# A change to a kernel

A Trainium2 kernel in Tile. Each change is traced through the code before it is run; then its result is given, and at the end why.

## The inputs

From the reference program:

~~~python
D_MODEL = 1024
BATCH = 1
SEQ = 512
DEPTH = 2
A_HEADS = 8
HEAD_DIM = 64
A_WIDTH = A_HEADS * HEAD_DIM
IDX_HEADS = 4
IDX_DIM = 64
TOPK_MAX = 256
Q_BLOCK = 128
ATTN_SCALE = HEAD_DIM ** -0.5
IDX_SCALE = (IDX_DIM ** -0.5) * (IDX_HEADS ** -0.5)
ROPE_THETA = 500000.0
ROT_DIM = HEAD_DIM // 4
B_HEADS = 4
B_DK = 32
B_DV = 64
B_KWIDTH = B_HEADS * B_DK
B_VWIDTH = B_HEADS * B_DV
GATE_RANK = 16
GATE_TAU = 16.0
CHUNK = 64
POOL_WINDOWS = (2, 4, 8, 16)
C_GROUPS = 4
C_GROUP_DIM = 64
C_WIDTH = C_GROUPS * C_GROUP_DIM
MIX_WIDTH = A_WIDTH + B_VWIDTH + C_WIDTH
SPLIT_SIZES = (
    A_WIDTH, A_WIDTH, A_WIDTH,
    IDX_HEADS * IDX_DIM, IDX_DIM, IDX_HEADS,
    B_KWIDTH, B_KWIDTH, B_VWIDTH, B_VWIDTH,
    GATE_RANK,
    C_WIDTH,
)
IN_WIDTH = sum(SPLIT_SIZES)
D_FF = 2816
CONV_WIDTH = 3
EPS = 1e-6
DEPTH_2 = 4
GRID_W = 64
CTX_LEN = 256
N_MIXERS = 3
MIX_WIDTH_2 = D_MODEL
A_HEADS_2 = 16
A_KV_HEADS = 4
A_GROUP = A_HEADS_2 // A_KV_HEADS
WIN_H = 8
WIN_W = 16
def setup_inputs(seed=0):
    out = dict(first_inputs(seed))
    for name, value in second_inputs(seed + 1).items():
        if name != "x":
            out[name + "_2"] = value
    return out
def setup_inputs(seed=0):
    import zlib
    import numpy as np
    out = dict(_drawn_inputs(seed))
    spreads = {}
    factors = {'b_gate': 8.0,
     'gla_norm_g': 5.83,
     'conv_b': 6.623,
     'final_norm_g': 2.865,
     'norm_g_2': 8.0,
     'ada_b_2': 7.922,
     'a_q_g_2': 8.0,
     'a_k_g_2': 8.0,
     'b_q_g_2': 8.0,
     'b_k_g_2': 8.0,
     'b_rpb_2': 8.0,
     'c_q_g_2': 8.0,
     'c_k_g_2': 8.0,
     'c_lam_q1_2': 64.0,
     'c_lam_k1_2': 64.0,
     'c_lam_q2_2': 7.657,
     'c_lam_k2_2': 8.0,
     'c_subln_g_2': 8.0}
    for name, (base, spread) in spreads.items():
        noise = np.random.default_rng([zlib.crc32(name.encode()), seed]).standard_normal(out[name].shape)
        drawn = base * np.exp(spread * noise) if base else spread * noise
        out[name] = __import__('jax').numpy.asarray(drawn.astype(out[name].dtype))
    for name, factor in factors.items():
        out[name] = (out[name] * factor).astype(out[name].dtype)
    return out
~~~

## The kernel

This version passes the check below. Parts that the changes do not touch are left out, as marked.

~~~python
import math
from contextlib import ExitStack
import numpy as np
import concourse.bass as bass
import concourse.tile as tile
from concourse import mybir
F32 = mybir.dt.float32
F16 = mybir.dt.float16
BF = mybir.dt.bfloat16
I32 = mybir.dt.int32
AF = mybir.ActivationFunctionType
OP = mybir.AluOpType
AX = mybir.AxisListType
PSUM = bass.MemoryType.PSUM
D = 1024
S = 512
# ... lines 17 to 21 left out
WS = 256.0
WI = 1.0 / WS
EPS = 1e-6
# ... lines 25 to 35 left out
def constants():
# ... lines 37 to 59 left out
    small = [iv[:, None], sg[:, None], (1.0 / w0)[:, None], (1.0 / w1)[:, None],
             (d < 64)[:, None] * 0 + EPS]
# ... lines 62 to 113 left out
        kind, j = i % 3, i // 3
# ... lines 115 to 149 left out
        kind, j = "abc"[i % 3], i // 3
# ... lines 151 to 181 left out
class Kern:
    def __init__(self, tc, I, out, dbg=None, stop=None):
# ... lines 184 to 193 left out
        with ExitStack() as es:
            self.es = es
            self.main()
    def dump(self, name, ap):
        if name in self.dbg:
            self.nc.gpsimd.dma_start(self.dbg[name], ap)
    def pool(self, name, bufs, space=None, es=None, side=None):
        kw = {"space": space, "reuse_waits": "tile"} if space else {"reuse_waits": "tile", "side": side}
        return (es or self.es).enter_context(self.tc.tile_pool(name=name, bufs=bufs, **kw))
    def after(self, us, fn):
        self.waiting.append([us, fn])
    def tick(self, us):
        for w in self.waiting:
            w[0] -= us
        while True:
            due = [w for w in self.waiting if w[0] <= 0]
            if not due:
                break
            self.waiting = [w for w in self.waiting if w[0] > 0]
            for w in due:
                w[1]()
        for c in list(self.chan):
            c[2] += us
            while c[2] >= c[1] and c in self.chan:
                c[2] -= c[1]
                if next(c[0], None) is None:
                    self.chan.remove(c)
    def run(self, gen):
        for us in gen:
            self.tick(us)
    def channel(self, gen, period):
        c = [gen, period, 0.0]
        self.chan.append(c)
        return c
    def drain(self, c):
        while c in self.chan:
            if next(c[0], None) is None:
                self.chan.remove(c)
    def settle(self):
        while self.waiting:
            self.tick(1.0)
    def main(self):
        nc, I = self.nc, self.I
        self.const = self.pool("const", 1)
        self.wst = self.pool("wst", 4)
        self.wp = self.pool("wp", 4)
        self.sm = self.pool("sm", 2)
        self.ps = self.pool("ps", 1, PSUM)
        self.xs = self.const.tile([128, KD, S], F32, name="x")
        self.x = self.xs
        self.hh = self.const.tile([128, KD, S], F16, name="hh")
        self.hl = self.const.tile([128, KD, S], F16, name="hl")
        self.mx = tuple(self.const.tile([128, KD, S], F16, name=n) for n in ("mxh", "mxl"))
        self.xc = self.mx[0].bitcast(F32)
        self.ch, self.cl = self.mx[1][:, :, :NC_], self.mx[1][:, :, NC_:]
        with ExitStack() as es0:
            self.b1 = self.pool("b1", 2, es=es0, side="right")
            self.nfs, self.nss = 6, 0
            with ExitStack() as es:
                self.p1 = self.pool("p1", 1, es=es)
                self.tmp = self.pool("tmp1", 2, es=es)
                with ExitStack() as es2:
                    pst = self.pool("pst", 1, es=es2)
                    xin = [pst.tile([128, 1024], F32, name=f"xin{t}") for t in range(4)]
                    for t in range(4):
                        nc.sync.dma_start(xin[t], I["x"][128 * t:128 * t + 128])
                    self.setup()
                    self.rope1()
                    self.psx, self.bank = self.pool("ps0", 1, PSUM, es=es2), 1024
                    self.start(xin, pst.tile([128, 1024], F32, name="xsq"))
                self.mix1(0)
                with ExitStack() as es2:
                    self.psx, self.bank = self.pool("ps1", 1, PSUM, es=es2), 1024
                    self.ffn(0)
                if self.stop == "L0":
                    self.settle()
                    return
                self.mix1(1)
            self.tmp = self.pool("tmp2", 2)
            self.psx, self.bank = self.pool("ps2", 1, PSUM), 1024
            self.nfs, self.nss = 4, 3
            self.ffn(1)
            if self.stop == "L1":
                self.settle()
                return
        for i in range(4):
            self.mixer(i)
            if self.stop == f"M{i}":
                self.settle()
                return
    def f(self, n=S):
        if n <= 256:
            t = self.tmp.tile([128, 256], F32, name="fs", tag="fs", bufs=self.nss)
        else:
            t = self.tmp.tile([128, S], F32, name="f", tag="f", bufs=self.nfs)
        return t[:, :n]
    def h(self, n=S):
        return self.tmp.tile([128, S], F16, name="h", tag="h", bufs=4)[:, :n]
    def psA(self, name="pj"):
        return self.ps.tile([128, 512], F32, name=name, tag="pj", bufs=2)
    def psS(self, name="S"):
        return self.psx.tile([128, self.bank], F32, name=name, tag="S", bufs=2)
    def psG(self, name="G"):
        return self.psx.tile([128, 512], F32, name=name, tag="G", bufs=2)
    def psT(self, name="T"):
        return self.ps.tile([128, 512], F32, name=name, tag="T", bufs=1)
    def psO(self, name="O"):
        return self.ps.tile([128, 512], F32, name=name, tag="O", bufs=1)
    def wunit(self, *key, nk=KD, ncol=128, sc=None):
        nc = self.nc
        st = self.wst.tile([128, 1024], F32, name="wst")
        n = nk * ncol
        nc.sync.dma_start(st[:, :n], self.I["wts"][self.wat[key]][:, :n])
        hi = self.wp.tile([128, 1024], F16, name="whi")
        lo = self.wp.tile([128, 1024], F16, name="wlo")
        s = WS if sc is None else sc
        self.nw += 1
        if self.share[self.nw % len(self.share)]:
            nc.scalar.activation(st[:, :n], st[:, :n], AF.Copy, scale=s)
            nc.scalar.copy(hi[:, :n], st[:, :n])
            nc.gpsimd.tensor_tensor(lo[:, :n], st[:, :n], hi[:, :n], op=OP.subtract)
        else:
            nc.scalar.activation(hi[:, :n], st[:, :n], AF.Copy, scale=s)
            nc.vector.scalar_tensor_tensor(lo[:, :n], st[:, :n], s, hi[:, :n], op0=OP.mult, op1=OP.subtract)
        v = lambda t: t[:, :n].rearrange("p (k c) -> p k c", k=nk)
        return v(hi), v(lo), nk
    def mm_fm(self, ps, units, c0, hh, hl, t0, t1, order=None):
        nc = self.nc
        kt = sum(u[2] for u in units)
        us = 3 * (t1 - t0) / 2400.0
        k = done = 0
        for hi, lo, nk in units:
            for kk in order or range(nk):
                a, b = hi[:, kk, c0:c0 + 128], lo[:, kk, c0:c0 + 128]
                n = kk if order else k
                u, v = (h[n][:, t0:t1] if isinstance(h, list) else h[:, n, t0:t1] for h in (hh, hl))
                nc.tensor.matmul(ps, a, u, start=(k == 0), stop=False)
                nc.tensor.matmul(ps, a, v, start=False, stop=False)
                nc.tensor.matmul(ps, b, u, start=False, stop=(k == kt - 1))
                k += 1
                done += us
                if done >= 2.0 and k < kt:
                    yield done
                    done = 0
        self.left = done
    def mm_tm(self, ps, unit, hh, hl, t0, t1):
        nc = self.nc
        hi, lo, nk = unit
        for t in range(t0, t1):
            d = ps[:, 128 * (t - t0):128 * (t - t0) + 128]
            for k in range(nk):
                a, b = hh[:, k, 128 * t:128 * t + 128], hl[:, k, 128 * t:128 * t + 128]
                nc.tensor.matmul(d, a, hi[:, k], start=(k == 0), stop=False)
                nc.tensor.matmul(d, a, lo[:, k], start=False, stop=False)
                nc.tensor.matmul(d, b, hi[:, k], start=False, stop=(k == nk - 1))
            if (t - t0) % 2 and t + 1 < t1:
                yield 2.6
        self.left = 2.6
    def rsq(self, a, shape, name):
        nc = self.nc
        y = self.sm.tile(list(shape), F32, name=name + "y")
        nc.gpsimd.tensor_tensor(y, a, self.mh[:, 0:1].to_broadcast(list(shape)), op=OP.pow)
        return y
    def setup(self):
# ... lines 358 to 375 left out
        cc = const.tile([128, 16], F32, name="cc")
        nc.gpsimd.dma_start(cc, I["cc"])
        th = self.sm.tile([128, 16], F32, name="cth")
        nc.scalar.activation(th, cc, AF.Tanh, scale=0.5)
        nc.vector.scalar_tensor_tensor(th, th, 1.0, cc, op0=OP.add, op1=OP.mult)
# ... lines 381 to 386 left out
        self.mod = const.tile([128, 4, 24, 2], F32, name="mod")
        self.adas = self.ada()
        self.nada = self.nmod = 0
    def ada(self):
        nc, I = self.nc, self.I
        for i in range(4):
            for c in range(6):
                w = []
                for k in range(4):
# ... lines 396 to 400 left out
                    nc.scalar.activation(hi, st, AF.Copy, scale=WS)
# ... lines 402 to 409 left out
                nc.scalar.copy(ev, pj)
                def rest(i=i, c=c, ev=ev):
# ... lines 412 to 414 left out
                    t = self.sm.tile([128, 4, 2], F32, name="adt")
                    v = pt.rearrange("p (b r a h c) -> p b c r a h", b=4, r=4, h=2, c=2)
                    nc.vector.tensor_reduce(t, v[:, :, :, :, 0], axis=AX.XY, op=OP.add)
                    nc.vector.scalar_tensor_tensor(
                        self.mod[:, i, 4 * c:4 * c + 4], t, WI,
# ... lines 420 to 430 left out
    def square(self, acc, c, x, g=1.0):
        nc = self.nc
        if c == 0:
            nc.scalar.activation(acc, x, AF.Square, scale=g)
            return
        sq = self.f(x.shape[-1])
        nc.scalar.activation(sq, x, AF.Square, scale=g)
        (nc.vector if c == KD - 1 else nc.gpsimd).tensor_tensor(acc, acc, sq, op=OP.add)
    def means(self, accs, then):
        nc = self.nc
        parts = []
        for acc in accs:
            hi, lo = (self.h(acc.shape[-1]).bitcast(BF) for _ in range(2))
            nc.scalar.copy(hi, acc)
            nc.vector.tensor_tensor(lo, acc, hi, op=OP.subtract)
            parts += [(hi[:, 128 * t:128 * t + 128], lo[:, 128 * t:128 * t + 128]) for t in range(acc.shape[-1] // 128)]
        def mm():
            pt = self.psT("ss")
# ... lines 449 to 451 left out
            ms = self.sm.tile([128, 8], F32, name="ms")[:, :len(parts)]
            nc.vector.tensor_scalar(ms, pt[:, :len(parts)], 1.0 / D, EPS, op0=OP.mult, op1=OP.add)
            then(ms)
        self.after(1.5, mm)
    def bcast(self, y, n4, ps):
        nc = self.nc
        rh = self.sm.tile([128, n4], F16, name="rh")
        rl = self.sm.tile([128, n4], F16, name="rl")
        nc.vector.tensor_scalar_mul(rh, y, GK)
        nc.vector.scalar_tensor_tensor(rl, y, GK, rh, op0=OP.mult, op1=OP.subtract)
        def mm():
            for t in range(n4):
# ... lines 464 to 467 left out
    def split_x(self, o, g, hh, hl):
        nc = self.nc
        nc.scalar.activation(hh[:, o], self.x[:, o], AF.Copy, scale=g[:, o:o + 1])
        nc.vector.scalar_tensor_tensor(hl[:, o], self.x[:, o], g[:, o:o + 1], hh[:, o], op0=OP.mult, op1=OP.subtract)
    def rstd1(self, acc, ms=None):
# ... lines 473 to 475 left out
        def then(ms):
            y = self.rsq(ms, [128, 4], "ln")
            nc.vector.tensor_scalar_mul(self.rt, y, WI)
            ps = self.psO("bc")
            mm = self.bcast(y, 4, ps)
            def fin():
                mm()
                nc.scalar.activation(self.rb, ps, AF.Copy, scale=WI / GK)
# ... lines 484 to 488 left out
    def start(self, xin, sq):
        nc = self.nc
        ms = self.sm.tile([128, 4], F32, name="ms")
        for t, st in enumerate(xin):
            for g in range(2):
# ... lines 494 to 498 left out
                (nc.vector.tensor_copy if g else nc.scalar.copy)(d, pt.rearrange("p (k c) -> p k c", k=4))
        for o in range(KD):
            self.split_x(o, self.g1[:, 0:8], self.hh, self.hl)
        for t, st in enumerate(xin):
            nc.scalar.activation(sq, st, AF.Square, accum_out=ms[:, t:t + 1])
        nc.vector.tensor_scalar(ms, ms, 1.0 / D, EPS, op0=OP.mult, op1=OP.add)
# ... lines 505 to 537 left out
    def rope_q(self, ps, scale=1.0):
# ... lines 539 to 542 left out
        nc.scalar.activation(u, ps, AF.Copy, scale=scale)
        ps = u
        nc.vector.stream_shuffle(sh, ps, [i + 8 if i < 8 else i - 8 if i < 16 else i for i in range(32)])
        nc.vector.tensor_tensor(y, ps, self.rcr, op=OP.mult)
# ... lines 547 to 549 left out
    def halves(self, y, n):
        nc = self.nc
        hi, lo = self.h(n), self.h(n)
        nc.scalar.copy(hi, y[:, :n])
# ... lines 554 to 568 left out
    def expo(self, su, q, segs, mask=None, bias=None, add=None):
# ... lines 570 to 581 left out
        nm = self.sm.tile([128, 1], F32, name="nm")
        if bias is None:
# ... lines 584 to 590 left out
            nc.scalar.activation(p[:, :w], s[:, :w], AF.Exp, bias=nm, scale=-1.0 if neg else 1.0, accum_out=su)
        else:
            mx = self.sm.tile([128, 1], F32, name="mx")
            nc.vector.tensor_reduce(mx, s[:, 256:512], axis=AX.X, op=OP.min)
            nc.vector.tensor_tensor_reduce(out=p[:, :256], in0=s[:, :256], in1=bias, op0=OP.add, op1=OP.min,
                                           scale=1.0, scalar=mx, accum_out=nm)
            s2 = self.sm.tile([128, 2], F32, name="su2")
            nc.scalar.activation(p[:, :256], p[:, :256], AF.Exp, bias=nm, scale=-1.0, accum_out=s2[:, 0:1])
            nc.scalar.activation(p[:, 256:512], s[:, 256:512], AF.Exp, bias=nm, scale=-1.0, accum_out=s2[:, 1:2])
            nc.vector.tensor_tensor(su, s2[:, 0:1], s2[:, 1:2], op=OP.add)
        return p, w
    def spread(self, p, w):
        nc = self.nc
        hl = self.pp.tile([128, 2 * self.wide], F16, name="hl", tag="phl", bufs=self.nbuf[1])
        nc.scalar.copy(hl[:, :w], p[:, :w])
# ... lines 606 to 632 left out
    def early1(self, l):
        nc = self.nc
        h = [[m[:, c] for c in (0,1,6,7)] for m in self.mx]
        for o in range(0, KD, 2):
            u = self.wunit("early", l, o, nk=4, ncol=256)
            for n in range(2):
# ... lines 639 to 641 left out
                nc.vector.scalar_tensor_tensor(self.x[:, o + n], ps, WI, self.x[:, o + n], op0=OP.mult, op1=OP.add)
# ... lines 643 to 651 left out
    def proj_out1(self, products, accs, g, hn):
        nc = self.nc
        for o, (us, c0, h, order) in enumerate(products):
# ... lines 655 to 657 left out
            nc.vector.scalar_tensor_tensor(self.x[:, o], ps, WI, self.x[:, o], op0=OP.mult, op1=OP.add)
# ... lines 659 to 663 left out
    def mix1(self, l):
        with ExitStack() as es:
            self.pm = self.pool("pm", 1, es=es)
            self.psx, self.bank = self.pool("psm", 1, PSUM, es=es), 512
# ... lines 668 to 670 left out
    def mixers1(self, l):
# ... lines 672 to 705 left out
        def put_misc(ps):
# ... lines 707 to 711 left out
            nc.scalar.copy(gl[0:16], mi[0:16])
# ... lines 713 to 744 left out
        def topk(t):
            for r in range(16):
                m8 = self.sm.tile([128, 8], F32, name=f"m8{t}")
# ... lines 748 to 761 left out
        def evac(dst, ps, by, scale=1.0):
# ... lines 763 to 765 left out
            nc.scalar.activation(u, ps, AF.Copy, scale=scale)
# ... lines 767 to 770 left out
        def put_rb(ps, n):
            z, th = (self.f().rearrange("p (t c) -> p t c", t=4) for _ in range(2))
            evac(z, ps, rt3)
            nc.scalar.activation(th, z, AF.Tanh, scale=0.5)
# ... lines 775 to 787 left out
        def put_v(ps, vh, vl):
            v = self.f().rearrange("p (t c) -> p t c", t=4)
            nc.vector.tensor_tensor(v, ps, rt3, op=OP.mult)
            nc.scalar.copy(vh, v)
            nc.gpsimd.tensor_tensor(vl, v, vh, op=OP.subtract)
        def attn(c, qs, kh, kl, vh, vl):
            for t in range(4):
                while t not in self.kept:
                    yield True
                su = self.sm.tile([128, 2], F32, name="su", bufs=6)
                for h in range(2):
# ... lines 799 to 801 left out
                    def second(t=t, h=h, pt=pt, su=su):
# ... lines 803 to 807 left out
                        if h:
                            ri = self.sm.tile([128, 2], F32, name="ri")
# ... lines 810 to 813 left out
                            def tr():
# ... lines 815 to 817 left out
                                nc.scalar.copy(self.mx[0][:, c, s], p[:, :128])
# ... lines 819 to 855 left out
    def gla(self, l, gl, qb, kb, vb, gr, wga):
# ... lines 857 to 867 left out
        nc.scalar.activation(t1, t1, AF.Tanh, scale=0.5)
# ... lines 869 to 877 left out
        nc.scalar.copy(b.rearrange("p n j -> p (n j)"), pb)
# ... lines 879 to 898 left out
        nc.scalar.copy(ket.rearrange("p t c -> p (t c)"), pt)
        yield True
        kvc = pm.tile([128, 16, 64], F32, name="kvc", tag="kvc")
        for m in range(4):
            r = 32 * m
            for n in range(2):
# ... lines 905 to 908 left out
                for h in range(4):
                    k = slice(32 * h, 32 * h + 32)
                    nc.scalar.copy(kvc[k].rearrange("p (t m) e -> p m t e", m=4)[:, m, 2 * n:2 * n + 2],
# ... lines 912 to 927 left out
        def decayed(s):
# ... lines 929 to 936 left out
            nc.scalar.activation(d, d, AF.Exp, scale=-1.0)
# ... lines 938 to 941 left out
        def spread(kt, half):
            x = kx[half]
            for h in range(4):
                r = slice(32 * h, 32 * h + 32)
                nc.scalar.copy(x[r, :, h], kt[r, 256 * half:256 * half + 256].rearrange("p (n j) -> p n j", n=8))
            return x
        ops = [decayed(levels[0])]
# ... lines 949 to 977 left out
        nc.scalar.copy(at, pt)
        yield True
        ob = pm.tile([128, 16, 64], F32, name="ob", tag="qi")
        sq = pm.tile([128, 16, 64], F32, name="obq", tag="kvc")
        for n in range(16):
# ... lines 983 to 993 left out
            if n % 8 == 7:
                d = slice(n - 7, n + 1)
                nc.scalar.copy(ob[:, d], pw)
                nc.scalar.activation(sq[:, d], pw, AF.Square)
            if n % 4 == 4 - 1 and n < 15:
                yield True
        ss = self.sm.tile([128, 16], F32, name="gss")
        nc.vector.tensor_reduce(ss, sq, axis=AX.X, op=OP.add)
        nc.vector.tensor_scalar(ss, ss, 1.0 / 64, EPS, op0=OP.mult, op1=OP.add)
        yield True
        y = self.rsq(ss, [128, 16], "gn")
# ... lines 1005 to 1008 left out
        nc.scalar.copy(gp[0], gr)
# ... lines 1010 to 1012 left out
        for v, dst, e in zip(gp, self.mx, (nc.scalar.copy, nc.vector.tensor_copy)):
# ... lines 1014 to 1028 left out
    def poolmix(self, l, uc, wpl):
        nc = self.nc
        for c in range(2):
# ... lines 1032 to 1044 left out
            t16 = self.sm.tile([128, 16], F32, name="p16")
# ... lines 1046 to 1049 left out
        for c in range(2):
# ... lines 1051 to 1056 left out
            nc.scalar.activation(mh, ps, AF.Copy, scale=g)
            nc.vector.scalar_tensor_tensor(ml, ps, g, mh, op0=OP.mult, op1=OP.subtract)
        self.pooled = True
    def ffn(self, l):
        with ExitStack() as es:
            self.pf = self.pool("pf", 1, es=es, side="right")
# ... lines 1063 to 1069 left out
    def ffn1(self, l, hf):
# ... lines 1071 to 1083 left out
        for k in range(KF):
# ... lines 1085 to 1091 left out
            nc.scalar.activation(t, a, AF.Identity, scale=w(2, k), bias=self.col1(l, "cb", k))
            nc.vector.scalar_tensor_tensor(t[:, 1:], a[:, :S - 1], w(1, k), t[:, 1:], op0=OP.mult, op1=OP.add)
            nc.vector.scalar_tensor_tensor(t[:, 2:], a[:, :S - 2], w(0, k), t[:, 2:], op0=OP.mult, op1=OP.add)
            nc.scalar.activation(th, t, AF.Tanh, scale=0.5)
# ... lines 1096 to 1100 left out
            nc.scalar.copy(to(gh[:, k]), by(t))
            nc.gpsimd.tensor_tensor(to(gl[:, k]), by(t), to(gh[:, k]), op=OP.subtract)
            if l and k % 2 and k < 2 * KD:
# ... lines 1104 to 1106 left out
                nc.scalar.copy(self.x[:, c], v)
# ... lines 1108 to 1118 left out
    def context(self):
# ... lines 1120 to 1127 left out
        for t in range(2):
            for g in range(2):
# ... lines 1130 to 1133 left out
                nc.scalar.copy(self.xc[:, 4 * g:4 * g + 4, 128 * t:128 * t + 128], pt.rearrange("p (k c) -> p k c", k=4))
# ... lines 1135 to 1146 left out
    def first_norm(self, accs):
        nc = self.nc
        g = self.g1[:, 32:40]
        a = self.sm.tile([128, 8], F32, name="ag")
        nc.vector.tensor_tensor(a, self.vec[0][:, 0], g, op=OP.mult)
        def chain(ms):
            y = self.rsq(ms[:, :4], [128, 4], "ln")
            v = ms[:, 4:]
            nc.vector.tensor_scalar_add(v, v, -EPS)
            nc.vector.tensor_tensor(v, v, y, op=OP.mult)
            nc.vector.tensor_tensor(v, v, y, op=OP.mult)
            nc.vector.tensor_scalar_add(v, v, EPS)
            z = self.rsq(v, [128, 4], "l2")
# ... lines 1160 to 1162 left out
            def fin():
# ... lines 1164 to 1168 left out
                self.after(12.0, scale)
            def scale():
                for c in range(KD):
                    t = self.f()
                    nc.vector.tensor_scalar(t, px, g[:, c:c + 1], 1.0 / GK, op0=OP.mult, op1=OP.mult)
                    nc.gpsimd.tensor_tensor(self.x[:, c], self.x[:, c], t, op=OP.mult)
                self.dump("xf", self.x)
            self.after(2.0, fin)
        self.means(accs, chain)
    def lam(self):
# ... lines 1179 to 1185 left out
        sm = self.sm.tile([128, 2], F32, name="lsm", bufs=1)
        nc.vector.tensor_reduce(sm, pr, axis=AX.X, op=OP.add)
        nc.vector.tensor_scalar_min(sm, sm, 88.0)
        nc.scalar.activation(sm, sm, AF.Exp)
        L = self.const.tile([128, 4], F32, name="lams")
        lam, ln, k, s = (L[:, n:n + 1] for n in range(4))
        nc.vector.scalar_tensor_tensor(s, sm[:, 0:1], lambda_init(2), sm[:, 1:2], op0=OP.add, op1=OP.subtract)
# ... lines 1193 to 1196 left out
        nc.vector.tensor_scalar(sm[:, 0:1], s, 64.0, 1e19, op0=OP.mult, op1=OP.min)
        nc.vector.tensor_scalar(sm[:, 1:2], s, 64e-19, 1.0, op0=OP.mult, op1=OP.max)
        nc.scalar.activation(sm, sm, AF.Ln)
        nc.vector.tensor_tensor(ln, sm[:, 0:1], sm[:, 1:2], op=OP.add)
        nc.vector.tensor_scalar(ln, ln, -1.0, math.log(64.0), op0=OP.mult, op1=OP.add)
        self.lams = L
    def vectors(self, i):
# ... lines 1204 to 1206 left out
        for n in range(2):
            nc.vector.scalar_tensor_tensor(A[:, n], self.mod[:, i, 8:16, n], 1.0, self.col2(i, "n", 0, 8),
                                           op0=OP.add, op1=OP.mult)
            nc.vector.tensor_scalar_mul(A[:, n], A[:, n], 1.0 / GK)
            nc.vector.tensor_copy(B[:, n], self.mod[:, i, 0:8, n])
            nc.vector.tensor_scalar_mul(G[:, n], self.mod[:, i, 16:24, n], WI)
        return A, B, G
    def stream(self, n):
        if n == CTX:
            return self.ch, self.cl, 0, NC_, S
        t0, nt = ((0, NC_), (NC_, NC_), None, (0, S))[n]
        return self.hh, self.hl, t0, nt, t0
    def norm_h(self, acc, v, n, slow=0):
        nc = self.nc
        def then(ms):
            y = self.rsq(ms, [128, 2], "ln")
            ps = self.psO("bc")
            mm = self.bcast(y, 2, ps)
            def fin():
                mm()
                rb = self.f(NC_)
                nc.scalar.copy(rb, ps[:, :NC_])
                k = 1 if n == CTX else 0
                for c in range(KD):
                    piece = lambda c=c: self.make_h(rb, v[0][:, k], v[1][:, k], n, c, slow)
                    if slow:
                        self.after(slow * (c + 2), piece)
                    else:
                        piece()
            self.after(1.6 + slow, fin)
        self.means([acc], then)
    def make_h(self, r, a, b, n, c, pf=False):
        nc = self.nc
        hh, hl, t0, nt, _ = self.stream(n)
        x = self.xc if n == CTX else self.x
        d = slice(t0, t0 + nt)
        t = self.pf.tile([128, nt], F32, name="ct", bufs=2) if pf else self.f()[:, :nt]
        u, v = hh[:, c, d], hl[:, c, d]
        nc.vector.scalar_tensor_tensor(t, x[:, c, d], a[:, c:c + 1], r, op0=OP.mult, op1=OP.mult)
        if c % 2:
            nc.scalar.activation(t, t, AF.Identity, bias=b[:, c:c + 1])
            nc.scalar.copy(u, t)
            nc.gpsimd.tensor_tensor(v, t, u, op=OP.subtract)
        else:
            nc.scalar.activation(u, t, AF.Identity, bias=b[:, c:c + 1])
            nc.vector.scalar_tensor_tensor(v, t, b[:, c:c + 1], u, op0=OP.add, op1=OP.subtract)
        if c == KD - 1:
            self.ready.add(n)
    def spare(self, limit):
        while self.nada < limit:
            next(self.adas, None)
            yield True
    def mixer(self, i):
        nc, I = self.nc, self.I
        kind, j, need = i % 3, i // 3, i < 3
        with ExitStack() as es:
            self.pl = self.pool("pl", 2, es=es)
            pl = self.pl
            G = self.vec[2]
            gv = pl.tile([128, 4, 64], F32, name="gv", bufs=1) if kind == 1 else self.f(256).rearrange("p (a d) -> p a d", a=4)
            nc.gpsimd.dma_start(gv.rearrange("p a d -> p (a d)"), I["gqk"][i:i + 1].to_broadcast([128, 256]))
            if kind != 1:
                self.rc2 = pl.tile([128, 2, 6, 64], F32, name="rc2", bufs=1)
                self.rs2 = pl.tile([128, 2, 4, 64], F32, name="rs2", bufs=1)
                rot = self.f().rearrange("p (a t d) -> p a t d", a=2, t=4)
                nc.gpsimd.dma_start(rot, I["rot"].rearrange("p (a t d) -> p a t d", a=2, t=4))
                for t, r, g in ((self.rc2[:, :, 0:4], rot[:, 0], 0), (self.rs2, rot[:, 1], 2)):
                    nc.gpsimd.tensor_tensor(t, r.unsqueeze(1).to_broadcast([128, 2, 4, 64]),
                                            gv[:, g:g + 2].unsqueeze(2).to_broadcast([128, 2, 4, 64]), op=OP.mult)
                nc.gpsimd.tensor_copy(self.rc2[:, :, 4:6], gv[:, 0:2].unsqueeze(2).to_broadcast([128, 2, 2, 64]))
            else:
                self.bm = pl.tile([128, 4, 4, 8], F32, name="bm", bufs=1)
                nc.gpsimd.dma_start(self.bm, I["bm"].rearrange("p (j m c) -> p j m c", j=4, m=4))
                self.gg2 = gv[:, 0]
                nc.vector.scalar_tensor_tensor(gv[:, 0], gv[:, 0], -0.125, gv[:, 1], op0=OP.mult, op1=OP.mult)
            self.wsub = None
            if kind == 2:
                self.wsub = pl.tile([128, 1], F32, name="wsub", bufs=1)
                nc.vector.tensor_scalar_mul(self.wsub, self.vec2[:, 4 * V2:4 * V2 + 1], (1.0 - lambda_init(i)) * WS)
            self.pipe, self.late, self.scores_at = [], [], []
            self.skew = (7,7,3)[kind]
            self.pp, self.nbuf, self.wide = pl, ((3,4,8),(3,4,8),(4,3,5))[kind], (NT, S, NT)[kind]
            self.kind = kind
            self.negq = kind == 1
            self.lead, self.gap = (1, 1, 2)[kind], 5
            self.kst = [(n, "stg" if kind else "phl", (1,2,2)[kind] if kind else self.nbuf[1]) for n in ("kst", "klt")]
            self.done = {LAT0: 0, LAT1: 0}
            if need:
                self.done[CTX] = 0
            queue = []
            def attns():
                while True:
                    while not queue:
                        yield True
                    n = queue.pop(0)
                    if n is None:
                        break
                    yield from n
                yield from self.flush()
            jobs = self.a_keys(i) if kind == 0 else []
            ca = self.channel(attns(), (1.6,2.6,2.6,1.6)[i])
            self.og = {}
            for g in range(8):
                while min(self.done.values()) < g + 1 - (3,2,2)[kind]:
                    self.tick(1.0)
                st = {"put": 0, "ok": False}
                jobs += self.proj_group(i, kind, g, need, st)
                self.run(self.work(jobs, g == 0, i))
                jobs = []
                if g == 6:
                    self.run(self.out_pair(0, G, need, i))
                queue.append(self.attn_group(i, kind, g, need, st))
                st["ok"] = True
            queue.append(None)
            while ca in self.chan:
                self.tick(1.0)
# ... lines 1323 to 1348 left out
        nc = self.nc
        g0, ng = OUTS[p]
        final = p == len(OUTS) - 1
        while min(self.done.values()) < (6 if final else g0 + ng):
            self.tick(1.0)
        m = 1024 // ng
        us = [self.wunit("mout", i, g0, n, nk=ng, ncol=m, sc=self.wsub) for n in range(1024 // m)]
        m //= 128
        og = [[self.og[g0 + k][n] for k in range(ng)] for n in range(2)]
        if final and need:
            v = self.vec = self.vectors(i + 1)
            self.ready = set()
        for n in ((CTX,) if need else ()) + ((LAT0, LAT1) if final else (LAT,)):
            while final and self.done[n] < 8:
                self.tick(1.0)
            _, _, t0, nt, at = self.stream(n)
            x, k = (self.xc, 1) if n == CTX else (self.x, 0)
            d = slice(t0, t0 + nt)
            if final and need:
                acc = self.tmp.tile([128, NC_], F32, name="acc", tag="acc", bufs=2)
            for o in range(KD):
                ps = self.psA()
                yield from self.mm_fm(ps[:, :nt], [us[o // m]], 128 * (o % m), og[0], og[1], at, at + nt, tuple(reversed(range(ng))))
                yield self.left
                nc.vector.scalar_tensor_tensor(x[:, o, d], ps[:, :nt], G[:, k, o:o + 1], x[:, o, d], op0=OP.mult, op1=OP.add)
                if final and need:
                    self.square(acc, o, x[:, o, d])
            if final and need:
                self.norm_h(acc, v, n)
            elif final:
                self.store(n)
    def pair_job(self, i, c0, done, ctx=True):
        nc = self.nc
        def unit():
            return [self.wunit("min", i, c0, e, nk=4, ncol=256) for e in range(2)]
        def part(us, n):
            hh, hl, t0, _, at = self.stream(n)
            ps = self.psA()
            for t in range(2):
                d = ps[:, 256 * t:256 * t + 256]
                s = slice(t0 + 128 * t, t0 + 128 * t + 128)
                for k in range(KD):
                    hi, lo, _ = us[k // 4]
                    nc.tensor.matmul(d, hh[:, k, s], hi[:, k % 4], start=(k == 0), stop=False)
                    nc.tensor.matmul(d, hh[:, k, s], lo[:, k % 4], start=False, stop=False)
                    nc.tensor.matmul(d, hl[:, k, s], hi[:, k % 4], start=False, stop=(k == KD - 1))
                yield 2.6
            done(ps.rearrange("p (t c) -> p t c", c=256), at // 128)
        return unit, part, ctx
    def heads(self, n4, then):
        nc = self.nc
        got = []
        def done(ps, t):
            if not got:
                got.extend((self.pl.tile([128, 6, 128], F32, name="u", bufs=2), self.sm.tile([128, 6, 2], F32, name="qss", bufs=4)))
            u, ss = got[:2]
            nc.scalar.activation(u[:, t:t + 2], ps, AF.Copy, scale=WI)
            sq = self.tmp.tile([128, 256], F32, name="sq", bufs=2)
            nc.scalar.activation(sq.rearrange("p (t c) -> p t c", t=2), ps, AF.Square)
            nc.vector.tensor_reduce(ss[:, t:t + 2].rearrange("p t h -> p (t h)"), sq.rearrange("p (a d) -> p a d", d=64),
                                    axis=AX.X, op=OP.add)
            got.append(2)
            if sum(got[2:]) < n4:
                return
            ss = ss[:, 0:n4].rearrange("p t h -> p (t h)")
            nc.vector.tensor_scalar(ss, ss, WI * WI / 64, EPS, op0=OP.mult, op1=OP.add)
            y = self.rsq(ss, [128, 2 * n4], "qn")
            then(u[:, :n4], y.rearrange("p (t h) -> p t h", h=2))
        return done
    def rope(self, u, n4, n):
        nc = self.nc
        sh = self.f()
        s4 = lambda v: v.rearrange("p t (a b d) -> p t a b d", b=2, d=16)
        a, o = s4(u[:, 0:4]), s4(sh.rearrange("p (t c) -> p t c", t=4))
        r = s4(self.rs2[:, n])
        for h in range(2):
            for b in range(2):
                k = slice(2 * h, 2 * h + 2)
                self.nc.gpsimd.tensor_tensor(o[:, :, k, b], a[:, :, k, 1 - b], r[:, :, :, b], op=OP.mult)
        v = u.rearrange("p t (h d) -> p t h d", h=2)
        self.nc.gpsimd.tensor_tensor(v, v, self.rc2[:, n, 0:n4].unsqueeze(2).to_broadcast([128, n4, 2, 64]), op=OP.mult)
        self.nc.vector.tensor_tensor(u[:, 0:4], u[:, 0:4], sh.rearrange("p (t c) -> p t c", t=4), op=OP.add)
    def scale(self, u, n4, y):
        v = u.rearrange("p t (h d) -> p (t h) d", h=2)
        self.nc.vector.tensor_tensor(v, v, y.rearrange("p t h -> p (t h)").unsqueeze(2).to_broadcast([128, 2 * n4, 64]),
                                 op=OP.mult)
    def put_query(self, u, n4, qs):
        nc = self.nc
        st = self.pl.tile([128, 2, 6, 2, 64], F16, name="qst", tag="stg", bufs=(1,2,2)[self.kind])[:, :, :n4]
        s = st.rearrange("p h t e d -> p t h e d")
        v = u.rearrange("p t (h d) -> p t h d", h=2)
        nc.scalar.copy(s[:, :, :, 0], v)
        self.nc.gpsimd.tensor_tensor(s[:, :, :, 1], v, s[:, :, :, 0], op=OP.subtract)
        if n4 == 6:
            nc.sync.dma_start_transpose(qs.rearrange("p h t c -> p (h t) c"), st.rearrange("p h t e d -> p (h t e d)"))
        else:
            for h in range(2):
                nc.sync.dma_start_transpose(qs[:, h, 0:n4], st[:, h].rearrange("p t e d -> p (t e d)"))
    def put_key(self, u, kh, kl):
        nc = self.nc
        v = u.rearrange("p t (h d) -> p t h d", h=2)
        sts = [self.pl.tile([128, 2, 6, 2, 64], F16, name=n, tag=t, bufs=b) for n, t, b in self.kst]
        a, b = (st.rearrange("p h t e d -> p t h e d")[:, :, :, 0] for st in sts)
        nc.scalar.copy(a, v)
        self.nc.gpsimd.tensor_tensor(b, v, a, op=OP.subtract)
        for st, dst in zip(sts, (kh, kl)):
            w = st.rearrange("p h t e d -> p (h t) e d")
            self.nc.vector.tensor_copy(w[:, :, 1], w[:, :, 0])
            nc.sync.dma_start_transpose(dst.rearrange("p h (t c) -> p (h t) c", c=128), st.rearrange("p h t e d -> p (h t e d)"))
    def put_v(self, ps, vh, vl):
        nc = self.nc
        nc.scalar.activation(vh, ps, AF.Copy, scale=WI)
        nc.vector.scalar_tensor_tensor(vl, ps, WI, vh, op0=OP.mult, op1=OP.subtract)
    def kv_job(self, kind, i, c, cv, kh, kl, vh, vl, st, after=None):
        def then(u, y):
            self.scale(u, 6, y)
            if kind != 1:
                self.rope(u, 6, 1)
            self.put_key(u, kh, kl)
            st["put"] += 1
        keys = self.heads(6, then)
        def done(ps, t):
            keys(ps[:, :, 0:128], t)
            self.put_v(ps[:, :, 128:256], vh[:, t:t + 2], vl[:, t:t + 2])
            if after:
                after()
        return self.pair_job(i, c, done)
    def a_keys(self, i):
        pl = self.pl
        kh = pl.tile([128, 4, NT], F16, name="kh", bufs=1)
        kl = pl.tile([128, 4, NT], F16, name="kl", bufs=1)
        vh = pl.tile([128, 6, 256], F16, name="vh", bufs=1)
        vl = pl.tile([128, 6, 256], F16, name="vl", bufs=1)
        self.kv = kh, kl, vh, vl
        self.ks = {"put": 0}
        jobs = []
        for c in range(2):
            h, d = slice(2 * c, 2 * c + 2), slice(128 * c, 128 * c + 128)
            jobs.append(self.kv_job(0, i, 1024 + 128 * c, 1280 + 128 * c, kh[:, h], kl[:, h], vh[:, :, d], vl[:, :, d],
                                    self.ks))
        return jobs
    def proj_group(self, i, kind, g, need, st):
        nc, pl = self.nc, self.pl
        jobs = []
        n4 = 6 if need else 4
        qs = pl.tile([128, 2, 6, 128], F16, name="qs", bufs=(3,2,2)[kind])
        st["qs"] = qs.rearrange("p h t c -> p h (t c)")
        if kind == 0:
            kh, kl, vh, vl = self.kv
            n = g // 2
            st["k"] = [(kh[:, n], kl[:, n])] * 2
            st["v"] = [(vh[:, :, 64 * n:64 * n + 64], vl[:, :, 64 * n:64 * n + 64])] * 2
        else:
            kh = pl.tile([128, 2, NT], F16, name="kh")
            kl = pl.tile([128, 2, NT], F16, name="kl")
            vh = pl.tile([128, 6, 128], F16, name="vh", bufs=(2,3,3)[kind])
            vl = pl.tile([128, 6, 128], F16, name="vl", bufs=(2,3,3)[kind])
            st["k"] = [(kh[:, h], kl[:, h]) for h in range(2)]
            st["v"] = [(vh, vl)] * 2
            if kind == 1:
                st["v"] = [(vh[:, :, 64 * h:64 * h + 64], vl[:, :, 64 * h:64 * h + 64]) for h in range(2)]
            got = []
            def after():
                got.append(1)
                if kind == 1 and len(got) == 3:
                    vx = st["vx"] = [pl.tile([128, 3, 128], F16, name=n, bufs=1) for n in ("vxh", "vxl")]
                    for d, v in zip(vx, (vh, vl)):
                        nc.sync.dma_start(d[0:64], v[64:128, 0:3])
                        nc.sync.dma_start(d[64:128], v[0:64, 1:4])
                    st["rp"] = pl.tile([128, 2, 384], F32, name="rpb")
                    nc.sync.dma_start(st["rp"], self.I["rpb"][:, 2 * g:2 * g + 2])
            jobs.append(self.kv_job(kind, i, 1024 + 128 * g, 2048 + 128 * g, kh, kl, vh, vl, st, after))
        if kind == 1:
            def then(u, y):
                self.scale(u, n4, y)
                v = u.rearrange("p t (h d) -> p (t h) d", h=2)
                self.nc.gpsimd.tensor_tensor(v, v, self.gg2.unsqueeze(1).to_broadcast([128, 2 * n4, 64]), op=OP.mult)
                self.put_query(u, n4, qs)
                st["put"] += 1
        else:
            def then(u, y):
                nc.vector.tensor_scalar_mul(y, y, 0.125)
                self.scale(u, n4, y)
                self.rope(u, n4, 0)
                self.put_query(u, n4, qs)
                st["put"] += 1
        queries = self.heads(n4, then)
        sz = st["sz"] = pl.tile([128, 6, 128], F32, name="sz", bufs=(3,3,3)[kind])
        def done(ps, t):
            queries(ps[:, :, 0:128], t)
            z, p = sz[:, t:t + 2], ps[:, :, 128:256]
            nc.scalar.activation(z, p, AF.Tanh, scale=0.5 * WI)
            nc.vector.scalar_tensor_tensor(z, z, 1.0, p, op0=OP.add, op1=OP.mult)
        jobs.append(self.pair_job(i, 128 * g, done, need))
        return jobs
    def attn_group(self, i, kind, g, need, st):
        nc, pl = self.nc, self.pl
        og = pl.tile([128, 2, NT], F16, name="og", bufs=6)
        self.og[g] = og[:, 0], og[:, 1]
        qs, sz = st["qs"], st["sz"]
        tiles = ([4, 5] if need else []) + list(range(4))
        got = []
        def put_og(os, t):
            if g < (6,6,6,0)[i]:
                for k, o in enumerate(os):
                    v = pl.tile([128, 256], F16, name="ohl", bufs=2)
                    nc.scalar.activation(v[:, :128], o, AF.Copy, scale=0.5 * WI)
                    nc.vector.scalar_tensor_tensor(v[:, 128:], o, 0.5 * WI, v[:, :128], op0=OP.mult, op1=OP.subtract)
                    getattr(nc, ("scalar","sync","sync")[1]).dma_start_transpose(og[:, :, 128 * (t + k):128 * (t + k) + 128], v)
            else:
                pt = self.psT()
                n = 128 * len(os)
                for k, o in enumerate(os):
                    nc.tensor.transpose(pt[:, 128 * k:128 * k + 128], o, self.identf)
                d = slice(128 * t, 128 * t + n)
                hi, lo = og[:, 0, d], og[:, 1, d]
                nc.scalar.activation(hi, pt[:, :n], AF.Copy, scale=0.5 * WI)
                nc.vector.scalar_tensor_tensor(lo, pt[:, :n], 0.5 * WI, hi, op0=OP.mult, op1=OP.subtract)
            got.extend(range(t, t + len(os)))
            for k in self.done:
                if 2 * k in got and 2 * k + 1 in got:
                    self.done[k] = g + 1
        if kind == 2:
            om = pl.tile([128, 6, 128], F32, name="om")
            ss = self.sm.tile([128, 6], F32, name="oss")
            def finish(ts):
                s = self.lams[:, 3:4]
                big = 3.4e38
                n = len(ts)
                a = min(ts)
                v = ss[:, a:a + n]
                nc.vector.tensor_scalar(v, v, s, big, op0=OP.mult, op1=OP.min)
                nc.vector.tensor_scalar(v, v, s, big, op0=OP.mult, op1=OP.min)
                ok = self.sm.tile([128, 6], F32, name="ook")[:, :n]
                nc.vector.tensor_scalar(ok, v, big, s, op0=OP.is_lt, op1=OP.mult)
                nc.vector.tensor_scalar(v, v, 1.0 / 128, EPS, op0=OP.mult, op1=OP.add)
                y = self.rsq(v, [128, n], "on")
                nc.vector.tensor_tensor(y, y, ok, op=OP.mult)
                def part(k):
                    os = []
                    for t in ts[2 * k:2 * k + 2]:
# ... lines 1590 to 1598 left out
        for t in tiles:
            cs = []
            su = self.sm.tile([128, 2], F32, name="su", bufs=6)
            for h in range(2):
# ... lines 1603 to 1631 left out
                if kind != 2:
                    pt = self.item(su[:, h:h + 1], q, segs, bias=bias)
                    def second(t=t, h=h, pt=pt, su=su, vb=vb):
                        c = slice(64 * h, 64 * h + 64)
                        if h == 0:
                            self.o = self.psO()[:, :128]
                            ri = self.sm.tile([128, 2], F32, name="ri")
# ... lines 1639 to 1648 left out
                else:
                    p, w = self.expo(su[:, h:h + 1], q, segs, add=None if h else self.lams[:, 1:2])
                    cs.append(p)
                    if h:
                        p0, p1 = cs
                        r = self.sm.tile([128, 2], F32, name="cr", bufs=4)
# ... lines 1655 to 1659 left out
                        def second(t=t, pt=pt, vb=vb, r=r[:, 0:1]):
                            o = self.psO()[:, :128]
                            self.pv(o, pt, vb)
                            nc.scalar.activation(om[:, t], o, AF.Copy, scale=r)
                            b = pl.tile([128, 128], F32, name="oo", bufs=2)
                            nc.scalar.activation(b, o, AF.Square, scale=r, accum_out=ss[:, t:t + 1])
# ... lines 1666 to 1673 left out
    def store(self, n):
        nc = self.nc
        dst = self.out.rearrange("(r m c) d -> m r c d", r=8, m=8)
        for t in (2 * n, 2 * n + 1):
# ... lines 1678 to 1681 left out
            nc.scalar.copy(st[:, 0:512], pt[:, 0:512])
# ... lines 1683 to 1697 left out
~~~

## The check

Each version is built for the chip and then run in the instruction-level simulator with its race detector on. The run must end, and the outputs must be finite and agree with the reference within bounds. A version can fail by a data race, a semaphore race, a deadlock, NaN or inf, wrong values, a read of memory that it has not written, or a refusal by the build. The simulator fills memory that was never written with NaN and refuses most reads of bytes that still belong to an earlier tile. Tile gives a tile its slot at its first write; tiles of one tag take their slots in the order in which the code first writes them, while other ready work may be reordered; a deadlock over slots is found when the kernel is built.

## Change 1, to the kernel above

~~~diff
--- before.py
+++ after.py
@@ -1404,15 +1404,15 @@
             u, ss = got[:2]
             nc.scalar.activation(u[:, t:t + 2], ps, AF.Copy, scale=WI)
             sq = self.tmp.tile([128, 256], F32, name="sq", bufs=2)
-            nc.scalar.activation(sq.rearrange("p (t c) -> p t c", t=2), ps, AF.Square)
+            nc.scalar.activation(sq.rearrange("p (t c) -> p t c", t=2), ps, AF.Square, scale=WI / 8)
             nc.vector.tensor_reduce(ss[:, t:t + 2].rearrange("p t h -> p (t h)"), sq.rearrange("p (a d) -> p a d", d=64),
                                     axis=AX.X, op=OP.add)
             got.append(2)
             if sum(got[2:]) < n4:
                 return
             ss = ss[:, 0:n4].rearrange("p t h -> p (t h)")
-            nc.vector.tensor_scalar(ss, ss, WI * WI / 64, EPS, op0=OP.mult, op1=OP.add)
-            y = self.rsq(ss, [128, 2 * n4], "qn")
+            y = self.sm.tile([128, 2 * n4], F32, name="qny")
+            nc.gpsimd.tensor_scalar(y, ss, EPS, -0.5, op0=OP.add, op1=OP.pow)
             then(u[:, :n4], y.rearrange("p (t h) -> p t h", h=2))
         return done
     def rope(self, u, n4, n):
@@ -1437,7 +1437,7 @@
         st = self.pl.tile([128, 2, 6, 2, 64], F16, name="qst", tag="stg", bufs=(1,2,2)[self.kind])[:, :, :n4]
         s = st.rearrange("p h t e d -> p t h e d")
         v = u.rearrange("p t (h d) -> p t h d", h=2)
-        nc.scalar.copy(s[:, :, :, 0], v)
+        nc.vector.tensor_copy(s[:, :, :, 0], v)
         self.nc.gpsimd.tensor_tensor(s[:, :, :, 1], v, s[:, :, :, 0], op=OP.subtract)
         if n4 == 6:
             nc.sync.dma_start_transpose(qs.rearrange("p h t c -> p (h t) c"), st.rearrange("p h t e d -> p (h t e d)"))
@@ -1449,7 +1449,7 @@
         v = u.rearrange("p t (h d) -> p t h d", h=2)
         sts = [self.pl.tile([128, 2, 6, 2, 64], F16, name=n, tag=t, bufs=b) for n, t, b in self.kst]
         a, b = (st.rearrange("p h t e d -> p t h e d")[:, :, :, 0] for st in sts)
-        nc.scalar.copy(a, v)
+        nc.vector.tensor_copy(a, v)
         self.nc.gpsimd.tensor_tensor(b, v, a, op=OP.subtract)
         for st, dst in zip(sts, (kh, kl)):
             w = st.rearrange("p h t e d -> p (h t) e d")
@@ -1461,9 +1461,9 @@
         nc.vector.scalar_tensor_tensor(vl, ps, WI, vh, op0=OP.mult, op1=OP.subtract)
     def kv_job(self, kind, i, c, cv, kh, kl, vh, vl, st, after=None):
         def then(u, y):
-            self.scale(u, 6, y)
             if kind != 1:
                 self.rope(u, 6, 1)
+            self.scale(u, 6, y)
             self.put_key(u, kh, kl)
             st["put"] += 1
         keys = self.heads(6, then)
@@ -1520,16 +1520,16 @@
             jobs.append(self.kv_job(kind, i, 1024 + 128 * g, 2048 + 128 * g, kh, kl, vh, vl, st, after))
         if kind == 1:
             def then(u, y):
-                self.scale(u, n4, y)
                 v = u.rearrange("p t (h d) -> p (t h) d", h=2)
                 self.nc.gpsimd.tensor_tensor(v, v, self.gg2.unsqueeze(1).to_broadcast([128, 2 * n4, 64]), op=OP.mult)
+                self.scale(u, n4, y)
                 self.put_query(u, n4, qs)
                 st["put"] += 1
         else:
             def then(u, y):
                 nc.vector.tensor_scalar_mul(y, y, 0.125)
+                self.rope(u, n4, 0)
                 self.scale(u, n4, y)
-                self.rope(u, n4, 0)
                 self.put_query(u, n4, qs)
                 st["put"] += 1
         queries = self.heads(n4, then)
~~~

### Trace

1. Hunks in order.
 - `heads`: the Square evacuation gains `scale=WI / 8`. The vector `tensor_scalar` on `ss` goes. `rsq` becomes an `sm` tile `qny` written by `nc.gpsimd.tensor_scalar(y, ss, EPS, -0.5, op0=OP.add, op1=OP.pow)`.
 - `put_query`: the fp16 high half into `stg` moves from ScalarE to VectorE.
 - `put_key`: the same move for the first `kst` tile.
 - `kv_job`: `scale` now follows `rope`.
 - `proj_group`, kind 1: `scale` follows the `gg2` product.
 - `proj_group`, other kinds: `scale` follows `rope`.

2. Is the mean square unchanged? Before: sum(ps²)·WI·WI/64 + EPS. Now each square is (ps·WI/8)² = ps²·WI²/64, the sum over 64 columns follows, and EPS is added in the pow instruction. WI/8 is 2^-11, so the scaling is exact short of the subnormal range. The two agree. `sq` is read only by the reduction printed next, so no other reader receives the smaller squares.

3. Is `ss` complete before the pow? With n4 = 6, `got` holds the two tiles and then 2, 2, 2. `sum(got[2:])` is 2, 4, 6, and the first two calls return. With n4 = 4, it returns once and continues at 4. Every `ss[:, t:t + 2]` below n4 has a reduction behind it: context gives 4..5, the latent parts give 0..3. The n4 = 4 slice leaves pairs 4 and 5 out, so no unwritten byte enters. The view is [128, 12] or [128, 8], equal to `y`.

4. Are operand and engine legal for the new instruction? `ss` and `y` are fp32 SBUF tiles; GpSimd touches no PSUM. Pow already runs on this engine in `rsq` as `tensor_tensor`; the form here is `tensor_scalar` with two immediates. The Trainium skill does not say which ALU operations GpSimd's `tensor_scalar` takes, so a small doubt remains about the build. Nothing printed contradicts the form. The order of operations is (ss + EPS) then ^-0.5, the reciprocal root. The base is at least 1e-6, so no NaN or infinity arises.

5. Does the slot arrangement change? `rsq` named its tile `name + "y"`, which for "qn" is `qny`, the new name. Pool `sm` has 2 buffers, and the width was already `2 * n4`. The first write remains after the last reduction. `y` now lives through `rope`: trip 0 takes slot 0, trip 1 slot 1, trip 2 needs trip 0's or trip 1's `scale` to have ended. That `scale` needs only trip 0's `rope`, whose GpSimd and VectorE instructions precede trip 2's pow in the code. `rope` takes its `f` slot for `sh` and releases it at its own closing add, without needing `scale`. No cycle forms.

6. Does scaling commute with `rope`? The 128 columns of u split as (a b d) with b = 2, d = 16, so a runs 0..3. Head h owns a = 2h and 2h+1, matching `k = slice(2 * h, 2 * h + 2)`. The swap reads `1 - b` within the same a, hence the same head and the same t. `y` has one factor per (t, h). The cosine product and closing add are also within (t, h), so the factor comes out exactly in algebra. For the context tiles t = 4, 5 only the `rc2` product applies, also linear. Both orders give the same value apart from fp32 rounding.

7. Is the query's 0.125 lost? `nc.vector.tensor_scalar_mul(y, y, 0.125)` still precedes `scale`, which reads y. Kind 1 carries -0.125 in `gg2`; that product varies with d only, while y varies with (t, h), so it commutes. Before scaling, u is the fp32 projection already multiplied by WI, and the fp16 split comes only after `scale`. There is no overflow risk in half precision from the reorder.

8. Do the moved copies have ordered inputs? VectorE `scale` writes u, VectorE `tensor_copy` reads it, then GpSimd subtracts the stored half. The automatic DRAIN after each VectorE op does not protect a read after write, but Tile tracks these tile accesses and places the semaphores. In `put_key`, the `tensor_copy` of `w[:, :, 1]` reads `w[:, :, 0]` in the same tile and is tracked likewise. Source and destination dims are those the ScalarE copy had, and dtype conversion fp32 to fp16 is an ordinary VectorE cast to SBUF. The shared port with GpSimd costs time only. The transposes still follow both writes.

9. Weighing: the algebra closes in every hunk, tags and first-write order stand, and each reader has a writer. The riskiest new access is the GpSimd pow reading `ss`, closed by `if sum(got[2:]) < n4: return` and by the unchanged `qny` slot. The remaining doubt is acceptance of that immediate form. The forecast is a pass.

Verdict before the run: it passes the check (chance of passing: 88 in 100).

### Result

The version was refused by the build.

~~~text
AssertionError: tensor_scalar on nc.gpsimd: op0=add and op1=pow must each be one of bypass, add, subtract, mult, max, min, is_equal, is_gt, is_ge, is_le, is_lt, the Pool engine's TENSOR_SCALAR op set (neuron-cc: NCC_IXCG966 "Instruction engine check failed (Pool)"; a bit-vector op pair is a Vector-engine-only form there, NCC_IBIR766). not_equal and the bit-vector ops run on nc.vector.tensor_scalar; divide, pow, mod and abs_max on neither engine's tensor_scalar
  line 1338, in work: yield from part(u, n)
  line 1396, in part: done(ps.rearrange("p (t c) -> p t c", c=256), at // 128)
  line 1471, in done: keys(ps[:, :, 0:128], t)
  line 1415, in done: nc.gpsimd.tensor_scalar(y, ss, EPS, -0.5, op0=OP.add, op1=OP.pow)
~~~

## Trying a fix

The message refuses `nc.gpsimd.tensor_scalar(y, ss, EPS, -0.5, op0=OP.add, op1=OP.pow)`, a line that the change added to `heads`. The Pool engine's `tensor_scalar` takes add, but not pow, and the text adds that pow runs on neither engine's `tensor_scalar`. Step 4 noticed the doubt and then let the form through, reasoning from `rsq`, whose pow is a `tensor_tensor` against `self.mh`, a different instruction. Moving the new line to VectorE would therefore be refused too. The repair has to supply (ss + EPS) and then the root through a form that builds. A Pool `tensor_scalar` with mult by 1.0 and add of EPS uses listed operations only, and `self.rsq` makes the same `qny` tile. The folded `WI / 8` and the move of the EPS addition off VectorE are kept. No other printed `tensor_scalar` carries pow.

~~~diff
--- before.py
+++ after.py
@@ -1412,6 +1412,6 @@
                 return
             ss = ss[:, 0:n4].rearrange("p t h -> p (t h)")
-            y = self.sm.tile([128, 2 * n4], F32, name="qny")
-            nc.gpsimd.tensor_scalar(y, ss, EPS, -0.5, op0=OP.add, op1=OP.pow)
+            nc.gpsimd.tensor_scalar(ss, ss, 1.0, EPS, op0=OP.mult, op1=OP.add)
+            y = self.rsq(ss, [128, 2 * n4], "qn")
             then(u[:, :n4], y.rearrange("p (t h) -> p t h", h=2))
         return done
~~~

Mult and add are both in the printed Pool set, and the pow returns to the `tensor_tensor` form that the passing kernel builds. The addition writes `ss` in place on 12 or 8 columns, all reduced before, and Tile orders the pow behind it. No tile or slot is added. What the refusal could have hidden is the reordered `scale` and `rope` or the copies moved to VectorE; steps 6 to 8 hold there, so a pass is likely. Chance of passing: 90 in 100.

The patched version passed the check.

The run confirms that the split form builds and that the outputs agree with the reference; the patched version was not run on a chip. The patch cures the fault and adds no ordering beyond its own data dependence. It gives up the fusion of addition and power: Pool now runs two instructions, and the power reads `self.mh` again. The reordered `scale` and the moved copies passed only together, so no hunk is proven alone.

## Why change 1 failed

The set of operations that an instruction accepts belongs to that instruction on that engine, and the build's message is the source of the rule here. Before the change, the mean's factor and EPS went through a VectorE `tensor_scalar` with mult and add, and `rsq` took the power with `nc.gpsimd.tensor_tensor`, whose second operand is a broadcast column of `self.mh`. That split protected these lines.

On a chip. The build refuses this version, so no program exists and nothing reaches a chip.

The trace in hindsight. Step 4 went wrong. It said "Pow already runs on this engine in `rsq` as `tensor_tensor`" and "Nothing printed contradicts the form", then carried the form on as a small doubt. The first sentence is true, but it is about another instruction and does not support the new form. Step 9 let an absence of evidence stand.

The printed code gave a warning, though no proof. `rsq` broadcasts the column `self.mh[:, 0:1]` as a second tensor just to take a power, and the printed callers prepare its argument in earlier instructions instead of folding EPS and the power into one. That detour should have made the new immediate form the leading suspicion; the builder's op list settles it.

Steps 2, 3 and 6, on which the values rest, recount correctly: a factor of 2^-11 before the square, which is 2^-22 after it and equals WI * WI / 64, three calls or two, and a factor constant per (t, h). The patched version keeps the smaller squares and the reordered scaling, and its run agrees with those steps.

To carry over. When a change moves an operation, here a power, into another instruction or onto another engine, check every op against the set allowed for that exact instruction on that engine; a `pow` accepted in `nc.gpsimd.tensor_tensor` says nothing about `tensor_scalar`.
